# A change to a kernel

A Trainium2 kernel in raw Bass. Each change is traced through the code before it is run; then its result is given, and at the end why.

## The inputs

From the reference program:

~~~python
D_MODEL = 2048
BATCH = 1
SEQ = 256
DEPTH = 2
CHUNK = 64
N_META = 16
N_MIXERS = 2
N_MLA = (DEPTH + N_MIXERS - 1) // N_MIXERS
N_LRU = DEPTH // N_MIXERS
MLA_HEADS = 16
Q_LORA = 512
KV_LORA = 512
QK_NOPE = 128
QK_ROPE = 64
V_HEAD = 128
ROPE_THETA = 10000.0
Q_BLOCK = 128
D_RNN = D_MODEL
RNN_BLOCKS = 16
RNN_BW = D_RNN // RNN_BLOCKS
CONV_W = 4
LRU_C = 8.0
D_FF = -(-8 * D_MODEL // (3 * 256)) * 256
RMS_EPS = 1e-6
NEG_BIG = -1e30
HEAD_DIM = 64
HALF_DIM = HEAD_DIM // 2
N_MIXERS_2 = 4
N_HEADS_PER_MIXER = 8
MIX_WIDTH = N_MIXERS_2 * N_HEADS_PER_MIXER * HEAD_DIM
IN_COLS = 4 * MIX_WIDTH + N_HEADS_PER_MIXER
N_QK_NORMED = 3
DILATED_SEGMENTS = ((128, 1), (512, 4), (2048, 16))
MOBA_BLOCK = 256
MOBA_TOPK = 3
MOBA_Q_CHUNK = 64
NEG = -1e30
SCALE = HEAD_DIM ** -0.5
_drawn_inputs = setup_inputs
def setup_inputs(seed=0):
    out = dict(first_inputs(seed))
    for name, value in second_inputs(seed + 1).items():
        if name != "x":
            out[name + "_2"] = value
    return out
def setup_inputs(seed=0):
    import zlib
    import numpy as np
    out = dict(_drawn_inputs(seed))
    spreads = {}
    factors = {'norm_mix': 4.079,
     'mla_q_norm': 8.0,
     'mla_kv_norm': 8.0,
     'lru_b_gate_a': 8.0,
     'lru_b_gate_x': 8.0,
     'norm_gain_2': 4.891,
     'q_norm_gain_2': 8.0,
     'k_norm_gain_2': 8.0}
    for name, (base, spread) in spreads.items():
        noise = np.random.default_rng([zlib.crc32(name.encode()), seed]).standard_normal(out[name].shape)
        drawn = base * np.exp(spread * noise) if base else spread * noise
        out[name] = __import__('jax').numpy.asarray(drawn.astype(out[name].dtype))
    for name, factor in factors.items():
        out[name] = (out[name] * factor).astype(out[name].dtype)
    return out
~~~

## The kernel

This version passes the check below. Parts that the changes do not touch are left out, as marked.

~~~python
from contextlib import ExitStack
import concourse.bass as bass
import numpy as np
from concourse import mybir
F32 = mybir.dt.float32
F32R = mybir.dt.float32r
ALU = mybir.AluOpType
ACT = mybir.ActivationFunctionType
X = mybir.AxisListType.X
P = 128
D = 2048
KD = D // P
META = 16
SEQ = 256
T = META + SEQ
EPS = 1e-6
NEG = -1e30
CHUNK = 64
Q_LORA = 512
KV_LORA = 512
# ... lines 21 to 25 left out
VH = 128
# ... lines 27 to 35 left out
RAW = 4
SLOT = 11 * 256
# ... lines 38 to 77 left out
    for q0, _, keys in QT:
# ... lines 79 to 94 left out
def build(nc, xT, vecs, tables, wf, mla_w_in, mla_w_uq, mla_w_ukv, mla_w_o, lru_w_in, lru_y_gates,
          lru_w_o, ffn_w_gu, ffn_w_down, w_in_2, w_out_2, outT):
    VC, NV = vector_columns()
    TC, NT = table_columns()
    with ExitStack() as ctx:
        sems = {}
        def sem(name):
            sems[name] = ctx.enter_context(nc.semaphore(name))
            return sems[name]
        def sb(name, shape, dt=F32, stack=ctx):
            return stack.enter_context(nc.sbuf_tensor(name, shape, dt))
        h = sb("h", [P, KD, T])
        x_hi = sb("x_hi", [P, KD, T], F32R)
        x_lo = sb("x_lo", [P, KD, T], F32R)
        raw = sb("raw", [P, RAW, SLOT])
        w_hi = sb("w_hi", [P, 2, SLOT], F32R)
        w_lo = sb("w_lo", [P, 2, SLOT], F32R)
        tab = sb("tab", [P, NT])
# ... lines 113 to 115 left out
        rstd = sb("rstd", [P, T])
        ones = sb("ones", [P, P])
        xn = sb("xn", [P, 4, T])
        with ExitStack() as s:
            c_hi = sb("c_hi", [P, 2 * NC_LORA, T], F32R, s)
            c_lo = sb("c_lo", [P, 2 * NC_LORA, T], F32R, s)
# ... lines 122 to 127 stand in the diff
            kn = sb("kn", [P, 2, T], F32, s)
            vT = sb("vT", [P, T], F32, s)
            vv = sb("vv", [P, 2, 3, VH], F32, s)
            r1 = sb("r1", [P, T], F32, s)
            r2 = sb("r2", [P, T], F32, s)
# ... lines 133 to 167 left out
        ps = ctx.enter_context(nc.psum_tensor("ps", [P, 8, 512], F32))
        def tb(name, rows=slice(0, P)):
            a, b = TC[name]
            return tab[rows, a:b]
        def vc(name, i=0, n=1):
            if isinstance(i, int):
# ... lines 174 to 179 stand in the diff
        pair_free = [sem("pair0_free"), sem("pair1_free")]
        tables_in = sem("tables_in")
        ones_made = sem("ones_made")
        vecs_in = sem("vecs_in")
        x_in = [sem(f"x_in{i}") for i in range(4)]
# ... lines 185 to 187 left out
        ss_made = sem("ss_made")
        ln_made = sem("ln_made")
        rstd_made = sem("rstd_made")
        xn_made = sem("xn_made")
        xhi_made = sem("xhi_made")
# ... lines 193 to 198 stand in the diff
        qn_made = sem("qn_made")
        qr_out = sem("qr_out")
        q_rot = sem("q_rot")
        r1_made = sem("r1_made")
        qr_made = sem("qr_made")
# ... lines 204 to 276 left out
        def after(place, turns, slots=4, blocks=1):
            return Place(place.n + turns * slots, place.p[0] + turns * blocks, place.p[1] + turns * blocks)
        IN = Place(0, 0, 0)
# ... lines 280 to 294 left out
        class Norm:
            def __init__(self, sq0, a0, n0, x0, hi0):
                self.sq0, self.a0, self.n0, self.x0, self.hi0 = sq0, a0, n0, x0, hi0
            def next(self, chunks, split=True, scaled=True):
# ... lines 299 to 305 stand in the diff
        N_FFN1 = N_MIX1.next(KD, scaled=False)
        N_FIN = N_FFN1.next(KD, scaled=False)
        N_B2 = N_FIN.next(KD, False)
        def unit_kind(u):
# ... lines 310 to 315 left out
        def cols(w, k0, kn, col, n=256):
            v = w.rearrange("(k p) n -> p k n", p=P)[:, k0:k0 + kn, :]
            return v[:, :, col:col + n] if isinstance(col, int) else v[:, :, bass.ds(col, n)]
        def slot_view(t, i, kn, n):
            return t[:, i, 0:kn * n].rearrange("p (k n) -> p k n", k=kn)
        def chunk_at(t, c):
            return t[:, c, :] if isinstance(c, int) else t[:, bass.ds(c, 1), :].rearrange("p o t -> p (o t)")
        W8 = 8 * 256
# ... lines 324 to 327 left out
        def _(sp):
            def load(n, rn, src, kn, width, first=False):
                if not first:
                    sp.wait_ge(lo_made, n - RAW + 1 + 4 * rn)
# ... lines 332 to 343 stand in the diff
            with sp.Fori(0, HEADS // 2) as r:
                for i in range(2):
                    load(HEAD.n + 2 * i, r, cols(mla_w_uq, 0, 4, (2 * r + i) * QK, QK), 4, QK)
                    load(HEAD.n + 2 * i + 1, r, cols(mla_w_ukv, 0, 4, (2 * r + i) * 256, 256), 4, 256)
            def square(place, w):
                with sp.Fori(0, 4) as r:
                    for i in range(4):
                        load(place.n + i, r, cols(w, 8 * (i // 2), 8, 512 * r + 256 * (i % 2)), 8, 256)
            def ffn(f):
                for half in range(2):
                    with sp.Fori(0, FT) as r:
# ... lines 355 to 375 left out
            sp.wait_ge(slot_done, B2.n)
            sp.dma_start(wf_raw[:].rearrange("p a b -> p (a b)"), wf).then_inc(wf_in, 16)
            with sp.Fori(0, 2) as layer:
                with sp.Fori(0, UNITS) as u:
                    for part in range(2):
                        for i in range(4):
                            src = w2[:, bass.ds(KD * layer + 8 * (i // 2), 8),
                                     bass.ds(MIX * (2 * part + i % 2) + 256 * u, 256)]
                            load(B2.n + 4 * part + i, 2 * u + LT * layer, src, 8, 256)
                with sp.Fori(0, 4) as r:
                    for i in range(4):
                        src = wo2[:, bass.ds(KD * layer + 8 * (i // 2), 8), bass.ds(512 * r + 256 * (i % 2), 256)]
                        load(B2.n + 8 * UNITS + i, r + LT * layer, src, 8, 256)
            end = after(B2, 2 * LT)
            sp.wait_ge(pair_free[0], end.p[0])
            sp.wait_ge(pair_free[1], end.p[1])
            sp.dma_start(outT.rearrange("(k p) t -> p k t", p=P), h[:, :, META:T]).then_inc(out_done, 16)
            sp.wait_ge(out_done, 16)
        @block.tensor
# ... lines 395 to 403 stand in the diff
                        for i, (w, a) in enumerate(((hi, a_hi), (hi, a_lo), (lo, a_hi))):
                            if moving_weights:
                                l, r = a[:, k0 + k, c], w[:, k, :]
                            else:
                                l, r = w[:, k, c], a[:, k0 + k, :]
                            mm = pe.matmul(out, l, r, start=first and k == 0 and i == 0,
                                           stop=last and k == kn - 1 and i == 2)
                if more:
                    mm = more()
                mm.then_inc(slot_done, 1)
            def bank(b, n=T, rows=slice(0, P)):
                return ps[rows, b, 0:n]
            def pair_wait(x, count):
                if not isinstance(count, int) or count > 0:
                    pe.wait_ge(pair_free[x], count)
            def turn(place, rn, rp, kn, a_hi, a_lo, tokens, at_chunk=None, behind=None, values=False,
                     more=None):
                for i in range(4):
                    x, last = i % 2, i >= 2
                    if not last:
                        pair_wait(x, place.p[x] + rp)
                    moving = values and x == 0
                    use_slot(place.n + i, rn, kn, 256, kn * last, a_hi, a_lo,
                             [(bank(2 * x + m, 256 if moving else tokens), slice(P * m, P * m + P)) for m in range(2)],
                             not last, last, moving, at_chunk if x == 0 else None, (more or {}).get(i))
                    if behind and i in behind:
                        behind[i]()
            def turns(place, count, kn, a_hi, a_lo, tokens, at_chunk=None, behind=None, add=0):
                turn(place, add, add, kn, a_hi, a_lo, tokens, at_chunk, behind)
                with pe.Fori(1, count) as r:
                    turn(place, r + add, r + add, kn, a_hi, a_lo, tokens)
            def sum_squares(nm, blocks, tokens, b=4, sym=0):
                pe.wait_ge(acc_made, nm.a0 + blocks + 1 + 9 * sym)
                for i in range(2):
                    mm = pe.matmul(bank(b, tokens), ones[:], acc[:, i, 0:tokens], start=i == 0, stop=i == 1)
                mm.then_inc(ss_made, 1)
            def normed(nm, sym=0):
                def at_chunk(k):
# ... lines 442 to 458 stand in the diff
                pair_wait(0, HEAD.p[0] + hs + 2 * r)
                use_slot(HEAD.n + 2 * hs, r, 4, QK, 0, *cq,
                         [(bank(0), slice(0, P)), (bank(1), slice(ROPE, QK))], True, True)
                if hs == 0:
                    pe.wait_ge(x_ready, N_KV.hi0 + NC_LORA)
                pair_wait(1, HEAD.p[1] + hs + 2 * r)
                n = HEAD.n + 2 * hs + 1
                pe.wait_ge(lo_made, n + 1 + 4 * r)
                hi, lo = slot_view(w_hi, n % 2, 4, 256), slot_view(w_lo, n % 2, 4, 256)
                passes = ((hi, ck[0]), (hi, ck[1]), (lo, ck[0]))
                for k in range(4):
                    for i, (w, a) in enumerate(passes):
# ... lines 471 to 477 stand in the diff
                mm.then_inc(slot_done, 1)
            def turn_values(hs, r):
                pe.wait_ge(vt_out, hs + 1 + 2 * r)
                for tt in range(3):
                    tn = min(P, T - P * tt)
                    mm = pe.transpose(ps[0:tn, 3, VH * tt:VH * tt + VH], vT[:, P * tt:P * tt + tn], tb("ident"))
                mm.then_inc(v_turned, 1)
            def scores(hs, r):
                u = hs % 2
                if hs == 0:
                    pe.wait_ge(kr_made, 1)
                pe.wait_ge(qr_made, hs + 1 + 2 * r)
                pe.wait_ge(kn_out, hs + 1 + 2 * r)
# ... lines 491 to 497 stand in the diff
                pe.wait_ge(mp_made, hs + 1 + 2 * r)
                idn = TC["ident"][0]
                for i, (q0, row, keys) in enumerate(QT):
                    a, b = QV[i]
                    rows = slice(row, row + b - a)
                    base = (0, 128, 384)[i]
                    for kt in range(-(-keys // P)):
                        n = min(P, keys - P * kt)
                        out = (ps[0:n, 6, a:b], ps[0:n, 6, T + a - 80:T + b - 80], ps[0:n, 7, 384:448])[kt]
                        mm = pe.transpose(out, ms[rows, base + P * kt:base + P * kt + n],
                                          tab[rows, idn + row:idn + row + b - a])
                mm.then_inc(mpt_made, 1)
            def values(hs, r):
                u = hs % 2
                pe.wait_ge(mpt_out, hs + 1 + 2 * r)
                pe.wait_ge(pair_free[1], HEAD.p[1] + hs + 1 + 2 * r)
# ... lines 514 to 523 left out
            pe.wait_ge(x_ready, N_Q.hi0 + NC_LORA)
# ... lines 525 to 545 left out
            def lru_turn(r, at_chunk=None):
                turn(LRU, LRT * r, LRT * r, 8, xh, xl, T, at_chunk,
                     {1: lambda: sum_squares(N_MIX1, 8, T)} if at_chunk else None)
                def gates(x):
# ... lines 550 to 552 left out
                    for c in range(2):
                        pe.wait_ge(xc_ready, 2 * x + c + 1 + 4 * r)
                        for g in range(2):
                            at = slice(W8 + P * (2 * c + g), W8 + P * (2 * c + g + 1))
                            hi, lo = w_hi[:, n % 2, at], w_lo[:, n % 2, at]
                            for i, (w, a) in enumerate(((hi, xc_hi), (hi, xc_lo), (lo, xc_hi))):
                                mm = pe.matmul(bank(4 + 2 * c + g), w, a[:, 2 * x + c, :], start=i == 0, stop=i == 2)
# ... lines 560 to 574 left out
            with pe.Fori(0, 2) as layer:
                def scores2(u):
# ... lines 577 to 581 left out
                    for hd in range(4):
                        rows = slice(64 * (hd % 2), 64 * (hd % 2) + 64)
                        q, k = qk[rows, hd // 2, :], qk[rows, 2 + hd // 2, :]
                        if m == 1:
                            pe.matmul(ps[:, 4 + hd, 0:256], k[:, 0:P], q, start=True, stop=True)
                            mm = pe.matmul(ps[:, 4 + hd, 256:384], k[:, P:256], q[:, P:256], start=True, stop=True)
# ... lines 588 to 590 left out
                        mm = pe.matmul(low, q[:, 0:P], k[:, 0:P], start=True, stop=not forget)
# ... lines 592 to 596 left out
                        mm = pe.matmul(high, q[:, P:256], k, start=True, stop=not forget)
                        if forget:
                            pe.matmul(high[:, 0:P], of(0), tb("upto8"), start=False, stop=False)
                            pe.matmul(high[:, P:256], of(0), tb("ones8"), start=False, stop=False)
                            mm = pe.matmul(high[:, P:256], of(1), tb("upto8"), start=False, stop=True)
                    mm.then_inc(s_made, 1)
                def turn_probs2(u):
                    if unit_kind(u)[0] == 1:
                        pe.wait_ge(sp_made, before(u, STICK) + 1 + 2 * layer)
                        for hd in range(4):
# ... lines 607 to 609 left out
                            mm = pe.matmul(ps[:, 4 + hd, 256:384], tb("after"), w[:, 256:384], start=True, stop=True)
                        mm.then_inc(after_made, 1)
                    else:
                        pe.wait_ge(p_made, 2 * (before(u, NORMED) + 1 + PER_LAYER[NORMED] * layer))
                        for hd in range(4):
                            for a in (0, 128, 256):
                                mm = pe.transpose(ps[:, 4 + hd, a:a + P], s2[:, hd, a:a + P], tb("ident"))
                        mm.then_inc(pt_made, 1)
                def values2(u):
                    pe.wait_ge(pt_ready, 2 * (u + 1 + UNITS * layer))
                    for hd in range(4):
# ... lines 621 to 624 left out
                        mm = pe.matmul(out[:, P:256], v2[:, 1, vh], p2[:, hd, 256:384], start=False, stop=True)
                    mm.then_inc(o_made, 1)
                def head_squares(u):
                    if unit_kind(u)[1]:
                        pe.wait_ge(sq2_made, before(u, NORMED) + 1 + PER_LAYER[NORMED] * layer)
                        for x in range(2):
                            mm = pe.matmul(ps[:, 5 + x, :], tb("pairs"),
                                           t1[:, 2 * x:2 * x + 2, :].rearrange("p a t -> p (a t)"), start=True, stop=True)
                        mm.then_inc(ss2_made, 1)
                def rotate(u):
                    if unit_kind(u)[2]:
                        pe.wait_ge(y2_made, before(u, ROTATED) + 1 + PER_LAYER[ROTATED] * layer)
                        for x in range(2):
                            mm = pe.matmul(ps[:, 6 + x, :], tb("swap"),
# ... lines 639 to 642 left out
                for u in range(UNITS):
                    place = after(B2, 2 * u)
                    turn(place, rl, rl, 8, xh2, xl2, SEQ, normed(N_B2, layer) if u == 0 else None)
                    if u == 0:
# ... lines 647 to 649 left out
                        for k in range(1, KD):
                            pe.matmul(ps[0:8, 7, 0:SEQ], wf_hl[:, k, 0:8], xl2[:, k, :], start=False, stop=False)
                            mm = pe.matmul(ps[0:16, 7, 0:SEQ], wf_hl[:, k, :], xh2[:, k, :], start=False, stop=k == KD - 1)
# ... lines 653 to 655 left out
                    def turn_forget():
                        pe.wait_ge(fT_made, 1 + layer)
                        for tt in range(2):
                            for part in range(2):
                                mm = pe.matmul(ps[:, 4, 8 * tt:8 * tt + 8], fT[:, P * tt:P * tt + P],
# ... lines 661 to 675 left out
                    behind = {0: behind_first, 2: lambda u=u: rotate(u)}
# ... lines 677 to 689 left out
        def _(act):
            def hi(n, rn, width):
                act.wait_ge(landed[n % RAW], 16 * (n // RAW + 1) + 16 * rn)
                if n >= 2:
                    act.wait_ge(slot_done, n - 1 + 4 * rn)
                act.activation(w_hi[:, n % 2, 0:width], raw[:, n % RAW, 0:width], ACT.Copy).then_inc(hi_made, 1)
            def square(nm, src, b, tokens, sym=0):
                if b >= 2:
                    act.wait_ge(acc_made, nm.a0 + b + 9 * sym)
                act.activation(sq[:, b % 2, :, 0:tokens], src, ACT.Square).then_inc(sq_made, 1)
            def rsqrt(nm, width, tokens, b=4, sym=0):
                act.wait_ge(ss_made, nm.n0 + 1 + sym)
                act.activation(rstd[:, 0:tokens], ps[:, b, 0:tokens], ACT.Ln, bias=EPS, scale=1.0 / width).then_inc(ln_made, 1)
                act.wait_ge(ln_made, nm.n0 + 1 + sym)
                act.activation(rstd[:, 0:tokens], rstd[:, 0:tokens], ACT.Exp, scale=-0.5).then_inc(rstd_made, 1)
            def upper(nm, chunks, to, tokens, sym=0, behind=None):
                for c in range(chunks):
                    act.wait_ge(xn_made, nm.x0 + c + 1 + 16 * sym)
                    act.activation(to[:, c, 0:tokens], xn[:, c % 4, 0:tokens], ACT.Copy).then_inc(xhi_made, 1)
                    if behind:
                        behind(c)
            def split(src, blocks, tokens):
                for b in blocks:
                    act.activation(x_hi[:, 2 * b:2 * b + 2, 0:tokens], src[:, 2 * b:2 * b + 2, :], ACT.Copy).then_inc(sp_hi, 1)
# ... lines 714 to 716 left out
            def turn(place, rn, width, read_out, tail, before_last=None):
                hi(place.n + 2, rn, width)
                if before_last:
                    before_last()
                hi(place.n + 3, rn, width)
                if tail:
                    hi(place.n + 4, rn, tail)
                read_out(0)
                if tail:
                    hi(place.n + 5, rn, tail)
                read_out(1)
            def nothing(x):
                pass
            def turns(place, count, width, read_out=lambda r: nothing, tail=None, add=0, begin=0):
                with act.Fori(begin, count - 1) as r:
                    turn(place, r + add, width, read_out(r), width)
                turn(place, count - 1 + add, width, read_out(count - 1), tail)
            def squares_of(place, nm, tokens, add=0, sym=0):
                def of(r):
                    def one(x):
                        act.wait_ge(pair_free[x], place.p[x] + 1 + r + add)
                        act.activation(sq[:, x, :, 0:tokens], h[:, bass.ds(4 * r + 2 * x, 2), T - tokens:T],
# ... lines 739 to 750 stand in the diff
                    src = ps[:, 2 * x:2 * x + 2, 0:T]
                    act.activation(cr[:, 4 * t + 2 * x:4 * t + 2 * x + 2, :], src, ACT.Copy)
                    act.wait_ge(acc_made, nm.a0 + 1)
                    act.activation(sq[:, x, :, :], src, ACT.Square).then_inc(sq_made, 1)
# ... lines 755 to 773 stand in the diff
                act.wait_ge(mpt_made, hs + 1 + 2 * r)
                act.activation(mpt[:, 0:464], ps[:, 6, 0:464], ACT.Copy)
                act.activation(mpt[0:16, 464:528], ps[0:16, 7, 384:448], ACT.Copy).then_inc(mpt_out, 1)
            def exps(hs, r):
                act.wait_ge(ms_max, hs + 1 + 2 * r)
                for i, (a, b) in enumerate(((0, 128), (128, 384), (384, 656))):
                    e = act.activation(ms[:, a:b], ms[:, a:b], ACT.Exp, bias=mstat[:, 0, i:i + 1], accum_out=mstat[:, 1, i:i + 1])
                e.then_inc(ms_exp, 1)
            def head_result(hs, r):
                act.wait_ge(mo_made, hs + 1 + 2 * r)
                dst = chunk_at(x_hi, hs if isinstance(r, int) else 2 * r + hs)
                act.activation(dst, ps[:, 7, 0:T], ACT.Copy).then_inc(mo_hi, 1)
            def head_step(hs, r, widths=(4 * QK, 4 * 256)):
                u = hs % 2
                hi(HEAD.n + 2 * hs + 2, r, widths[0])
                act.wait_ge(slot_done, HEAD.n + 2 * hs + 1 + 4 * r)
                act.activation(qn[:, u, :], ps[:, 0, 0:T], ACT.Copy).then_inc(qn_made, 1)
                act.wait_ge(kn_done, hs + 1 + 2 * r)
                act.activation(kn[:, u, :], ps[:, 2, 0:T], ACT.Copy).then_inc(kn_out, 1)
                hi(HEAD.n + 2 * hs + 3, r, widths[1])
                act.wait_ge(slot_done, HEAD.n + 2 * hs + 2 + 4 * r)
                act.activation(vT[:], ps[:, 3, 0:T], ACT.Copy).then_inc(vt_out, 1)
# ... lines 796 to 798 left out
                act.activation(vv[:, u, 0:2, :], ps[:, 3, 0:2 * VH].rearrange("p (a v) -> p a v", a=2), ACT.Copy)
                act.activation(vv[0:16, u, 2, :], ps[0:16, 3, 2 * VH:3 * VH], ACT.Copy).then_inc(pair_free[1], 1)
# ... lines 801 to 805 left out
                head_step(1, r)
                head_step(2, r)
            head_step(HEADS - 1, 0, (W8, W8))
            hi(WO.n + 2, 0, W8)
# ... lines 810 to 818 stand in the diff
                    turn(place, r, width, squares(r), width)
                hi(place.n + 2, 3, width)
                hi(place.n + 3, 3, width)
                scaled_upper(nm, range(8), gain, tokens)
# ... lines 823 to 825 left out
                scaled_upper(nm, range(8, 12), gain, tokens)
                squares(3)(1)
                scaled_upper(nm, range(12, 16), gain, tokens)
# ... lines 829 to 836 left out
            def ffn(f, nm, tokens, next_norm, next_gain):
                for half in range(2):
                    place = up_place(f, half)
                    base = FT * (2 * f + half)
                    def read_out(r):
                        def one(x):
                            if x == 0:
                                act.wait_ge(pair_free[0], place.p[0] + r + 1)
                                act.activation(sil[:, :, 0:tokens], sil[:, :, 0:tokens], ACT.Silu).then_inc(sil_made, 1)
                            else:
                                act.wait_ge(gated_made, base + r + 1)
                                act.activation(hid_hi[:, bass.ds(2 * r, 2), 0:tokens], gated[:, :, 0:tokens],
                                               ACT.Copy).then_inc(hidhi_made, 1)
# ... lines 850 to 869 left out
            def gate_functions(r, chunks):
                act.wait_ge(sig_made, 4 * r + chunks[-1] + 1)
                for c in chunks:
                    k = 4 * r + c
                    for to, row in ((la, 1), (lb, 2), (lt, 3)):
                        e = act.activation(to[:, c, :], lr[:, c, :], ACT.Tanh if row == 3 else ACT.Exp,
                                           scale=lvec[:, row, k:k + 1] if isinstance(k, int) else lvec[:, row, bass.ds(k, 1)])
# ... lines 877 to 885 left out
            def lru_turn(r, first, before_tail=None):
# ... lines 887 to 891 left out
                def sigmoids(x):
                    act.wait_ge(slot_done, LRU.n + 4 + x + 3 + 4 * rn)
                    for c in (2 * x, 2 * x + 1):
                        for g, to in enumerate((lr, li)):
                            s = act.activation(to[:, c, :], ps[:, 4 + 2 * (c % 2) + g, 0:T], ACT.Sigmoid,
                                               bias=vc(("b_ga", "b_gx")[g], c + 4 * r))
# ... lines 898 to 954 left out
            with act.Fori(0, 2) as layer:
# ... lines 956 to 960 left out
                def exps2(u):
# ... lines 962 to 969 left out
                    for hd in range(4):
                        for i, (a, b) in enumerate(((0, 128), (128, 384))):
                            e = act.activation(s2[:, hd, a:b], s2[:, hd, a:b], ACT.Exp,
                                               bias=st2[:, 0, 4 * i + hd:4 * i + hd + 1],
# ... lines 974 to 982 left out
                for u in range(UNITS):
# ... lines 984 to 1012 left out
                    def values_gates(x):
                        act.wait_ge(slot_done, n + 4 + x + 3 + 4 * rl)
                        if x == 0:
                            act.activation(v2[:], ps[:, 0:2, 0:256], ACT.Copy).then_inc(pair_free[0], 1)
                        else:
                            if u > 0:
                                act.wait_ge(y_made, u + UNITS * layer)
                            act.activation(g2[:], ps[:, 2:4, 0:SEQ], ACT.Silu).then_inc(pair_free[1], 1)
# ... lines 1021 to 1038 left out
        def _(dve):
            def lo(n, rn, width):
                dve.wait_ge(hi_made, n + 1 + 4 * rn)
                dve.tensor_tensor(w_lo[:, n % 2, 0:width], raw[:, n % RAW, 0:width],
                                  w_hi[:, n % 2, 0:width].bitcast(F32), ALU.subtract).then_inc(lo_made, 1)
            def clear(nm, sym=0):
                if nm.n0 > 0:
                    dve.wait_ge(ss_made, nm.n0 + sym)
                dve.memset(acc[:], 0.0).then_inc(acc_made, 1)
            def accumulate(nm, b, tokens, sym=0):
                dve.wait_ge(sq_made, nm.sq0 + b + 1 + 8 * sym)
                dve.wait_ge(acc_made, nm.a0 + b + 1 + 9 * sym)
# ... lines 1051 to 1057 stand in the diff
                                      hi_to[:, c, 0:tokens].bitcast(F32), ALU.subtract).then_inc(x_ready, 1)
                for c in range(chunks):
                    dst = xn[:, c % 4, 0:tokens] if lo_to is not None else src[:, c, :]
                    dve.scalar_tensor_tensor(dst, src[:, c, :], gain(c), rstd[:, 0:tokens],
                                             ALU.mult, ALU.mult).then_inc(xn_made, 1)
                    if lo_to is not None and c > 0:
                        lower(c - 1)
                    if behind:
                        behind(c)
                if lo_to is not None:
                    lower(chunks - 1)
            def split(src, blocks, tokens, count):
                for b in blocks:
                    dve.wait_ge(sp_hi, count + b + 1)
                    dve.tensor_tensor(x_lo[:, 2 * b:2 * b + 2, 0:tokens], src[:, 2 * b:2 * b + 2, :],
                                      x_hi[:, 2 * b:2 * b + 2, 0:tokens].bitcast(F32), ALU.subtract).then_inc(sp_ready, 1)
# ... lines 1074 to 1076 left out
            def turn(place, rn, width, read_out, tail):
                lo(place.n + 2, rn, width)
                lo(place.n + 3, rn, width)
                if tail:
                    lo(place.n + 4, rn, tail)
                read_out(0)
                if tail:
                    lo(place.n + 5, rn, tail)
                read_out(1)
# ... lines 1086 to 1089 left out
            def add_residual(place, tokens, nm=None, add=0, sym=0):
                def of(r):
                    def one(x):
# ... lines 1093 to 1095 left out
                        if nm is not None and not (isinstance(r, int) and r == 0 and x == 0):
                            b = 2 * r + x - 1
                            dve.wait_ge(sq_made, b + (nm.sq0 + 1) + 8 * sym)
                            dve.wait_ge(acc_made, b + (nm.a0 + 1) + 9 * sym)
                            dve.tensor_tensor(acc[:, :, 0:tokens], acc[:, :, 0:tokens],
                                              sq[:, 1 - x, :, 0:tokens], ALU.add).then_inc(acc_made, 1)
# ... lines 1102 to 1111 left out
            def into_norm(place, width, nm, gain, tokens, begin=0):
                ro = add_residual(place, tokens, nm)
                def scaled_lower(chunks):
                    for c in chunks:
                        dve.wait_ge(xhi_made, nm.hi0 + c + 1)
                        dve.scalar_tensor_tensor(x_lo[:, c, 0:tokens], h[:, c, T - tokens:T], gain(c),
                                                 x_hi[:, c, 0:tokens].bitcast(F32), ALU.mult, ALU.subtract).then_inc(x_ready, 1)
# ... lines 1119 to 1127 left out
                lo(place.n + 5, 3, W8)
                ro(3)(1)
                scaled_lower(range(8, 12))
                accumulate(nm, 7, tokens)
                scaled_lower(range(12, 16))
# ... lines 1133 to 1150 stand in the diff
                accumulate(N_KV, x, T)
# ... lines 1152 to 1157 stand in the diff
            top = slice(64, P)
            dve.wait_ge(tables_in, 16)
            cosq, sinq = tb("cos", top), tb("sin", top)
            dve.wait_ge(pair_free[0], 3)
            dve.tensor_tensor(r1[top, :], kr_raw[top, :], cosq, ALU.mult).then_inc(kr_part, 1)
            dve.wait_ge(kr_rot, 1)
            dve.tensor_tensor(r2[top, :], ps[top, 6, 0:T], sinq, ALU.mult).then_inc(kr_part, 1)
            dve.wait_ge(kr_part, 2)
            dve.tensor_tensor(kr[top, :], r1[top, :], r2[top, :], ALU.add).then_inc(kr_made, 1)
            def head_result(hs, r):
                dve.wait_ge(mo_hi, hs + 1 + 2 * r)
                k = hs if isinstance(r, int) else 2 * r + hs
                dve.tensor_tensor(chunk_at(x_lo, k), ps[:, 7, 0:T], chunk_at(x_hi, k).bitcast(F32),
                                  ALU.subtract).then_inc(mo_ready, 1)
            def head_step(hs, r, widths=(4 * QK, 4 * 256)):
                dve.wait_ge(slot_done, HEAD.n + 2 * hs + 1 + 4 * r)
                dve.tensor_copy(qr_raw[top, :], ps[top, 1, 0:T]).then_inc(qr_out, 1)
                dve.wait_ge(qr_out, hs + 1 + 2 * r)
                dve.tensor_tensor(r1[top, :], qr_raw[top, :], cosq, ALU.mult).then_inc(r1_made, 1)
                lo(HEAD.n + 2 * hs + 2, r, widths[0])
                dve.wait_ge(q_rot, hs + 1 + 2 * r)
                dve.wait_ge(qn_made, hs + 1 + 2 * r)
                dve.tensor_tensor(r2[top, :], ps[top, 1, 0:T], sinq, ALU.mult).then_inc(pair_free[0], 1)
                dve.wait_ge(pair_free[0], HEAD.p[0] + hs + 1 + 2 * r)
                dve.wait_ge(r1_made, hs + 1 + 2 * r)
                dve.tensor_tensor(qr[top, :], r1[top, :], r2[top, :], ALU.add).then_inc(qr_made, 1)
# ... lines 1184 to 1188 left out
                dve.scalar_tensor_tensor(ms[:, AB:AB + T], ps[:, 5, 0:T], MLA_SCALE, tab[:, ma + AB:ma + AB + T],
                                         ALU.mult, ALU.add).then_inc(ms_masked, 1)
# ... lines 1191 to 1216 left out
            def ffn_gain(f):
                return lambda c: vc("norm_ffn", KD * f + c)
            into_norm(WO, W8, N_FFN0, ffn_gain(0), T, 1)
            def ffn(f, nm, tokens, next_norm, next_gain):
                for half in range(2):
                    place = up_place(f, half)
                    base = FT * (2 * f + half)
                    def read_out(r):
# ... lines 1225 to 1231 stand in the diff
                            dve.wait_ge(slot_done, place.n + 4 + 4 * r)
                            dve.tensor_tensor(gated[:, :, 0:tokens], ps[:, 2:4, 0:tokens], rms(tokens),
                                              ALU.mult).then_inc(pair_free[1], 1)
                            dve.wait_ge(pair_free[1], place.p[1] + 1 + r)
                            dve.wait_ge(sil_made, base + 1 + r)
# ... lines 1237 to 1240 left out
                            dve.tensor_tensor(hid_lo[:, at, 0:tokens], gated[:, :, 0:tokens],
                                              hid_hi[:, at, 0:tokens].bitcast(F32), ALU.subtract).then_inc(hid_ready, 1)
# ... lines 1243 to 1256 left out
            def factors():
# ... lines 1258 to 1263 left out
                e, s, s_s, sp = (lvec[:, i, :] for i in (1, 2, 4, 5))
# ... lines 1265 to 1278 left out
                dve.tensor_scalar(lvec[:, 3, :], sp, LRU_C, None, ALU.mult).then_inc(lvec_chain, 1)
            def scan_arguments(r):
                dve.wait_ge(abt_made, 2 + 2 * r)
                dve.tensor_tensor(xc[:], xc[:], li[:], ALU.mult)
                dve.scalar_tensor_tensor(lb[:], lb[:], 1.0, lt[:], ALU.add, ALU.mult).then_inc(arg_made, 1)
            def scans(r):
# ... lines 1285 to 1287 left out
                for c in range(4):
                    dve.tensor_tensor_scan(xc[:, c, :], la[:, c, :], lb[:, c, :], 0.0,
                                           ALU.mult, ALU.add).then_inc(scan_step, 1)
# ... lines 1291 to 1293 left out
                    two = yb[:, bass.ds(4 * r + 2 * i, 2), :]
                    dve.tensor_tensor(two, two, xc[:, 2 * i:2 * i + 2, META:T], ALU.mult).then_inc(lru_out, 1)
            def lru_turn(r, first, before_tail=None):
                rn = LRT * r
# ... lines 1298 to 1304 stand in the diff
                    dve.wait_ge(pair_free[x], LRU.p[x] + 1 + rn)
                    for w in range(CONV):
                        for c in range(2):
                            chunk = 2 * x + c
                            src, dst = xb[:, chunk, w:w + T], xc[:, chunk, :]
                            wv = vc("conv_w", KD * w + chunk + 4 * r)
                            if w == 0:
                                i = dve.tensor_scalar(dst, src, wv, vc("conv_b", chunk + 4 * r), ALU.mult, ALU.add)
# ... lines 1313 to 1316 left out
                def conv_lower(x):
                    for c in (2 * x, 2 * x + 1):
                        dve.wait_ge(xch_made, c + 1 + 4 * r)
                        dve.tensor_tensor(xc_lo[:, c, :], xc[:, c, :], xc_hi[:, c, :].bitcast(F32),
                                          ALU.subtract).then_inc(xc_ready, 1)
# ... lines 1322 to 1376 left out
            with dve.Fori(0, 2) as layer:
# ... lines 1378 to 1441 left out
                for u in range(UNITS):
# ... lines 1443 to 1462 left out
                    else:
                        dve.wait_ge(f_turned, 1 + layer)
                        bias = vec[:, bass.ds(VC["fb2"] + 8 * layer, 8)].unsqueeze(1).broadcast_to([P, 2, 8])
# ... lines 1466 to 1550 left out
~~~

## The check

Each version is built for the chip and then run in the instruction-level simulator with its race detector on. The run must end, and the outputs must be finite and agree with the reference within bounds. A version can fail by a data race, a semaphore race, a deadlock, NaN or inf, wrong values, a read of memory that it has not written, or a refusal by the build. The simulator fills memory that was never written with NaN and refuses most reads of bytes that still belong to an earlier tile. The race detector takes semaphore waits and drains, with what follows from them, as order. Queue order serves between TensorE's matmuls and transposes, except in the row-tile case below; on another engine it does not order a compute instruction's write after an earlier compute instruction's read, whatever the distance. It also counts as data races, when nothing orders them, two engines on one PSUM bank and 32-partition quadrant, reads included; two matmuls from different row tiles of one tiling mode into one bank and quadrant; and two Pool instructions in which different Q7 cores both read or both write the same 16 partitions, the cores being counted from each operand's start partition. A wait on an engine's compute instruction covers its earlier compute instructions. Most reads of SBUF or PSUM bytes last written under another tensor's name are refused, padding included.

## Change 1, to the kernel above

~~~diff
--- before.py
+++ after.py
@@ -122,6 +122,9 @@
             cr = sb("cr", [P, 2 * NC_LORA, T], F32, s)
             kr_raw = sb("kr_raw", [P, T], F32, s)
             kr = sb("kr", [P, T], F32, s)
+            rmix = sb("rmix", [P, T], F32, s)
+            eps_r = sb("eps_r", [P, T], F32, s)
+            mean_eps = sb("mean_eps", [P, T], F32, s)
             qn = sb("qn", [P, 2, T], F32, s)
             qr_raw = sb("qr_raw", [P, T], F32, s)
             qr = sb("qr", [P, T], F32, s)
@@ -174,6 +177,11 @@
                 return vec[:, VC[name] + i:VC[name] + i + n]
             return vec[:, bass.ds(VC[name] + i, n)]
         landed = [sem(f"landed{i}") for i in range(RAW)]
+        first_in = sem("first_in")
+        first_hi = sem("first_hi")
+        first_lo = sem("first_lo")
+        rmix_made = sem("rmix_made")
+        eps_added = sem("eps_added")
         hi_made = sem("hi_made")
         lo_made = sem("lo_made")
         slot_done = sem("slot_done")
@@ -193,6 +201,7 @@
         x_ready = sem("x_ready")
         sp_hi = sem("sp_hi")
         sp_ready = sem("sp_ready")
+        rope_padded = sem("rope_padded")
         kr_rot = sem("kr_rot")
         kr_part = sem("kr_part")
         kr_made = sem("kr_made")
@@ -299,7 +308,7 @@
                 b = chunks // 2
                 return Norm(self.sq0 + b, self.a0 + b + 1, self.n0 + 1, self.x0 + chunks * scaled, self.hi0 + chunks * split)
         N_MIX0 = Norm(0, 0, 0, 0, 0)
-        N_Q = N_MIX0.next(KD)
+        N_Q = N_MIX0.next(KD, scaled=False)
         N_KV = N_Q.next(NC_LORA)
         N_FFN0 = N_KV.next(NC_LORA)
         N_MIX1 = N_FFN0.next(KD, scaled=False)
@@ -332,12 +341,20 @@
                 sp.dma_start(slot_view(raw, n % RAW, kn, width), src).then_inc(landed[n % RAW], 16)
             def latents(t):
                 for i in range(4):
-                    load(4 * t + i, 0, cols(mla_w_in, 8 * (i // 2), 8, 512 * t + 256 * (i % 2)), 8, 256, t == 0)
+                    load(4 * t + i, 0, cols(mla_w_in, 8 * (i // 2), 8, 512 * t + 256 * (i % 2)), 8, 256)
             xv = xT.rearrange("(k p) t -> p k t", p=P)
-            for i in range(4):
+            def tokens_in(i):
                 sp.dma_start(h[:, 4 * i:4 * i + 4, :], xv[:, 4 * i:4 * i + 4, :]).then_inc(x_in[i], 16)
+            tokens_in(0)
             sp.dma_start(vec[:], vecs).then_inc(vecs_in, 16)
-            latents(0)
+            sp.dma_start(slot_view(raw, 0, 8, 256)[:, 0:4, :], cols(mla_w_in, 0, 4, 0)).then_inc(first_in, 16)
+            sp.dma_start(slot_view(raw, 0, 8, 256)[:, 4:8, :], cols(mla_w_in, 4, 4, 0)).then_inc(landed[0], 16)
+            tokens_in(1)
+            load(1, 0, cols(mla_w_in, 0, 8, 256), 8, 256, True)
+            tokens_in(2)
+            load(2, 0, cols(mla_w_in, 8, 8, 0), 8, 256, True)
+            tokens_in(3)
+            load(3, 0, cols(mla_w_in, 8, 8, 256), 8, 256, True)
             sp.dma_start(tab[:], tables).then_inc(tables_in, 16)
             latents(1)
             load(8, 0, cols(mla_w_in, 0, KD, Q_LORA + KV_LORA - ROPE, P), KD, P)
@@ -395,9 +412,12 @@
         def _(pe):
             def use_slot(n, rn, kn, width, k0, a_hi, a_lo, outs, first, last, moving_weights=False, at_chunk=None,
                          more=None):
-                pe.wait_ge(lo_made, n + 1 + 4 * rn)
+                if n != IN.n:
+                    pe.wait_ge(lo_made, n + 1 + 4 * rn)
                 hi, lo = slot_view(w_hi, n % 2, kn, width), slot_view(w_lo, n % 2, kn, width)
                 for k in range(kn):
+                    if n == IN.n and k % 4 == 0:
+                        pe.wait_ge((first_lo, lo_made)[k // 4], 1)
                     if at_chunk is not None:
                         at_chunk(k0 + k)
                     for out, c in outs:
@@ -442,17 +462,18 @@
                     pe.wait_ge(x_ready, nm.hi0 + k + 1 + 16 * sym)
                 return at_chunk
             xh, xl = x_hi[:, :, :], x_lo[:, :, :]
-            swap_top = tab[64:P, TC["swap"][0]:TC["swap"][1]]
+            swap = tb("swap")
             pe.wait_ge(ones_made, 1)
-            sum_squares(N_MIX0, 8, T)
             turn(IN, 0, 0, 8, xh, xl, T, normed(N_MIX0))
+            sum_squares(N_MIX0, 8, T, 6)
             turn(Place(4, 1, 1), 0, 0, 8, xh, xl, T, behind={1: lambda: sum_squares(N_Q, 2, T, 4)})
             pe.wait_ge(pair_free[0], 2)
             use_slot(8, 0, KD, P, 0, xh, xl, [(bank(0), slice(0, P))], True, True)
             sum_squares(N_KV, 2, T, 5)
             pe.wait_ge(tables_in, 16)
+            pe.wait_ge(rope_padded, 4)
             pe.wait_ge(pair_free[0], 3)
-            pe.matmul(bank(6), swap_top, kr_raw[64:P, :], start=True, stop=True).then_inc(kr_rot, 1)
+            pe.matmul(bank(6), swap, kr_raw[:], start=True, stop=True).then_inc(kr_rot, 1)
             cq = (c_hi[:, 0:NC_LORA, :], c_lo[:, 0:NC_LORA, :])
             ck = (c_hi[:, NC_LORA:, :], c_lo[:, NC_LORA:, :])
             def project(hs, r):
@@ -471,7 +492,7 @@
                         mm = pe.matmul(bank(2), w[:, k, 0:P], a[:, k, :], start=k == 0 and i == 0, stop=k == 3 and i == 2)
                 mm.then_inc(kn_done, 1)
                 pe.wait_ge(qr_out, hs + 1 + 2 * r)
-                pe.matmul(bank(1), swap_top, qr_raw[64:P, :], start=True, stop=True).then_inc(q_rot, 1)
+                pe.matmul(bank(1), swap, qr_raw[:], start=True, stop=True).then_inc(q_rot, 1)
                 for k in range(4):
                     for i, (w, a) in enumerate(passes):
                         mm = pe.matmul(bank(3), w[:, k, P:2 * P], a[:, k, :], start=k == 0 and i == 0, stop=k == 3 and i == 2)
@@ -491,7 +512,7 @@
                 for i, (q0, _, keys) in enumerate(QT):
                     out = (ps[:, 4, 0:128], ps[:, 4, 128:384], ps[:, 5, 0:T])[i]
                     pe.matmul(out, qn[:, u, q0:q0 + P], kn[:, u, 0:keys], start=True, stop=False)
-                    mm = pe.matmul(out, qr[64:P, q0:q0 + P], kr[64:P, 0:keys], start=False, stop=True)
+                    mm = pe.matmul(out, qr[:, q0:q0 + P], kr[:, 0:keys], start=False, stop=True)
                 mm.then_inc(ms_made, 1)
             def turn_probs(hs, r):
                 pe.wait_ge(mo_ready, hs + 1 + 2 * r)
@@ -739,12 +760,30 @@
                                        ACT.Square).then_inc(sq_made, 1)
                     return one
                 return of
-            for b in range(8):
-                act.wait_ge(x_in[b // 2], 16)
+            def scaled_upper(nm, chunks, gain, tokens):
+                for c in chunks:
+                    act.activation(x_hi[:, c, 0:tokens], h[:, c, T - tokens:T], ACT.Copy, scale=gain(c)).then_inc(xhi_made, 1)
+            def mix_gain(c):
+                return vc("norm_mix", c)
+            act.wait_ge(vecs_in, 16)
+            act.wait_ge(x_in[0], 16)
+            scaled_upper(N_MIX0, range(4), mix_gain, T)
+            act.wait_ge(first_in, 16)
+            act.activation(w_hi[:, 0, 0:W8 // 2], raw[:, 0, 0:W8 // 2], ACT.Copy).then_inc(first_hi, 1)
+            act.wait_ge(landed[0], 16)
+            act.activation(w_hi[:, 0, W8 // 2:W8], raw[:, 0, W8 // 2:W8], ACT.Copy).then_inc(hi_made, 1)
+            act.wait_ge(x_in[1], 16)
+            scaled_upper(N_MIX0, range(4, 8), mix_gain, T)
+            hi(1, 0, W8)
+            for b in range(4):
                 square(N_MIX0, h[:, 2 * b:2 * b + 2, :], b, T)
-            rsqrt(N_MIX0, D, T)
-            hi(0, 0, W8)
-            upper(N_MIX0, KD, x_hi, T, behind=lambda c: hi(1, 0, W8) if c == 4 else None)
+            act.wait_ge(x_in[2], 16)
+            scaled_upper(N_MIX0, range(8, 12), mix_gain, T)
+            hi(2, 0, W8)
+            act.wait_ge(x_in[3], 16)
+            scaled_upper(N_MIX0, range(12, 16), mix_gain, T)
+            for b in range(4, 8):
+                square(N_MIX0, h[:, 2 * b:2 * b + 2, :], b, T)
             for t, nm in enumerate((N_Q, N_KV)):
                 def latents(x):
                     act.wait_ge(slot_done, 4 * t + x + 3)
@@ -755,19 +794,30 @@
                     act.wait_ge(sq_made, nm.sq0 + x + 1)
                     act.sem_inc(pair_free[x], 1)
                 if t == 0:
-                    turn(IN, 0, W8, latents, W8)
+                    hi(3, 0, W8)
+                    hi(4, 0, W8)
+                    latents(0)
+                    hi(5, 0, W8)
+                    latents(1)
+                    act.wait_ge(ss_made, N_MIX0.n0 + 1)
+                    act.activation(rmix[:], ps[:, 6, 0:T], ACT.Ln, bias=EPS, scale=1.0 / D).then_inc(ln_made, 1)
+                    act.wait_ge(ln_made, N_MIX0.n0 + 1)
+                    act.activation(rmix[:], rmix[:], ACT.Exp, scale=-0.5).then_inc(rmix_made, 1)
                 else:
                     hi(6, 0, W8)
                     hi(7, 0, W8)
                     hi(8, 0, KD * P)
                     latents(0)
                     latents(1)
-            rsqrt(N_Q, Q_LORA, T, 4)
+            def latent_rsqrt(nm):
+                act.wait_ge(eps_added, nm.n0)
+                act.activation(rstd[:], mean_eps[:], ACT.Ln).then_inc(ln_made, 1)
+                act.wait_ge(ln_made, nm.n0 + 1)
+                act.activation(rstd[:], rstd[:], ACT.Exp, scale=-0.5).then_inc(rstd_made, 1)
+            latent_rsqrt(N_Q)
             upper(N_Q, NC_LORA, c_hi[:, 0:NC_LORA, :], T)
             hi(HEAD.n, 0, 4 * QK)
-            act.wait_ge(slot_done, 9)
-            act.activation(kr_raw[64:P, :], ps[64:P, 0, 0:T], ACT.Copy).then_inc(pair_free[0], 1)
-            rsqrt(N_KV, KV_LORA, T, 5)
+            latent_rsqrt(N_KV)
             upper(N_KV, NC_LORA, c_hi[:, NC_LORA:, :], T)
             hi(HEAD.n + 1, 0, 4 * 256)
             def probs_out(hs, r):
@@ -810,9 +860,6 @@
             probs_out(HEADS - 1, 0)
             hi(WO.n + 3, 0, W8)
             head_result(HEADS - 1, 0)
-            def scaled_upper(nm, chunks, gain, tokens):
-                for c in chunks:
-                    act.activation(x_hi[:, c, 0:tokens], h[:, c, T - tokens:T], ACT.Copy, scale=gain(c)).then_inc(xhi_made, 1)
             def into_norm(place, width, nm, gain, tokens, begin=0):
                 squares = squares_of(place, nm, tokens)
                 with act.Fori(begin, 3) as r:
@@ -1051,7 +1098,7 @@
                 dve.tensor_tensor(acc[:, :, 0:tokens], acc[:, :, 0:tokens],
                                   sq[:, b % 2, :, 0:tokens], ALU.add).then_inc(acc_made, 1)
             def norm(nm, src, chunks, gain, hi_to, lo_to, tokens, sym=0, behind=None):
-                dve.wait_ge(rstd_made, nm.n0 + 1 + sym)
+                dve.wait_ge(rstd_made, nm.n0 + sym)
                 def lower(c):
                     dve.wait_ge(xhi_made, nm.hi0 + c + 1 + 16 * sym)
                     dve.tensor_tensor(lo_to[:, c, 0:tokens], xn[:, c % 4, 0:tokens],
@@ -1133,18 +1180,46 @@
             def rms(tokens):
                 return rstd[:, 0:tokens].unsqueeze(1).broadcast_to([P, 2, tokens])
             dve.memset(ones[:], 1.0).then_inc(ones_made, 1)
+            for t in (kr_raw, kr, qr_raw, qr):
+                dve.memset(t[0:64, :], 0.0).then_inc(rope_padded, 1)
             clear(N_MIX0)
-            for b in range(8):
-                accumulate(N_MIX0, b, T)
-            lo(0, 0, W8)
             dve.sem_inc(mo_ready, 1)
             dve.wait_ge(vecs_in, 16)
-            norm(N_MIX0, h, KD, lambda c: vc("norm_mix", c), x_hi, x_lo, T,
-                 behind=lambda c: lo(1, 0, W8) if c == 4 else None)
+            def mix_lower(chunks):
+                for c in chunks:
+                    dve.wait_ge(xhi_made, c + 1)
+                    dve.scalar_tensor_tensor(x_lo[:, c, :], h[:, c, :], vc("norm_mix", c), x_hi[:, c, :].bitcast(F32),
+                                             ALU.mult, ALU.subtract).then_inc(x_ready, 1)
+            mix_lower(range(4))
+            dve.wait_ge(first_hi, 1)
+            dve.tensor_tensor(w_lo[:, 0, 0:W8 // 2], raw[:, 0, 0:W8 // 2], w_hi[:, 0, 0:W8 // 2].bitcast(F32),
+                              ALU.subtract).then_inc(first_lo, 1)
+            dve.wait_ge(hi_made, 1)
+            dve.tensor_tensor(w_lo[:, 0, W8 // 2:W8], raw[:, 0, W8 // 2:W8], w_hi[:, 0, W8 // 2:W8].bitcast(F32),
+                              ALU.subtract).then_inc(lo_made, 1)
+            mix_lower(range(4, 8))
+            lo(1, 0, W8)
+            for b in range(4):
+                accumulate(N_MIX0, b, T)
+            mix_lower(range(8, 12))
+            lo(2, 0, W8)
+            mix_lower(range(12, 16))
+            for b in range(4, 8):
+                accumulate(N_MIX0, b, T)
+            lo(3, 0, W8)
             clear(N_Q)
-            turn(IN, 0, W8, lambda x: accumulate(N_Q, x, T), W8)
+            dve.tensor_scalar(eps_r[:], ps[:, 6, 0:T], EPS / D, EPS * EPS, ALU.mult, ALU.add)
+            lo(4, 0, W8)
+            accumulate(N_Q, 0, T)
+            lo(5, 0, W8)
+            accumulate(N_Q, 1, T)
             lo(6, 0, W8)
             clear(N_KV)
+            def latent_mean(nm, b):
+                dve.wait_ge(ss_made, nm.n0 + 1)
+                dve.scalar_tensor_tensor(mean_eps[:], ps[:, b, 0:T], 1.0 / Q_LORA, eps_r[:],
+                                         ALU.mult, ALU.add).then_inc(eps_added, 1)
+            latent_mean(N_Q, 4)
             lo(7, 0, W8)
             lo(8, 0, KD * P)
             for x in range(2):
@@ -1152,6 +1227,10 @@
             norm(N_Q, cr[:, 0:NC_LORA, :], NC_LORA, lambda c: vc("q_norm", c),
                  c_hi[:, 0:NC_LORA, :], c_lo[:, 0:NC_LORA, :], T)
             lo(HEAD.n, 0, 4 * QK)
+            dve.wait_ge(slot_done, 9)
+            dve.wait_ge(rmix_made, 1)
+            dve.tensor_tensor(kr_raw[64:P, :], ps[64:P, 0, 0:T], rmix[64:P, :], ALU.mult).then_inc(pair_free[0], 1)
+            latent_mean(N_KV, 5)
             norm(N_KV, cr[:, NC_LORA:, :], NC_LORA, lambda c: vc("kv_norm", c),
                  c_hi[:, NC_LORA:, :], c_lo[:, NC_LORA:, :], T)
             lo(HEAD.n + 1, 0, 4 * 256)
@@ -1225,7 +1304,7 @@
                         def one(x):
                             if x == 0:
                                 dve.wait_ge(slot_done, place.n + 3 + 4 * r)
-                                dve.wait_ge(rstd_made, nm.n0 + 1)
+                                dve.wait_ge(rstd_made, nm.n0)
                                 dve.tensor_tensor(sil[:, :, 0:tokens], ps[:, 0:2, 0:tokens], rms(tokens),
                                                   ALU.mult).then_inc(pair_free[0], 1)
                                 return
@@ -1298,7 +1377,7 @@
                 def x_half(x):
                     dve.wait_ge(slot_done, LRU.n + x + 3 + 4 * rn)
                     if first:
-                        dve.wait_ge(rstd_made, N_MIX1.n0 + 1)
+                        dve.wait_ge(rstd_made, N_MIX1.n0)
                     dve.tensor_tensor(xb[:, 2 * x:2 * x + 2, CONV - 1:], ps[:, 2 * x:2 * x + 2, 0:T], rms(T),
                                       ALU.mult).then_inc(pair_free[x], 1)
                 def conv(x):
~~~

### Trace

1. The hunks in order.
- New SBUF tensors `rmix`, `eps_r`, `mean_eps`, [P,T] fp32, about 3.2 KiB per partition.
- New semaphores `first_in`, `first_hi`, `first_lo`, `rmix_made`, `eps_added`, `rope_padded`.
- `N_Q = N_MIX0.next(KD, scaled=False)`: `x0` no longer advances by 16.
- SP: token loads interleaved with weight loads; slot 0 comes in two halves (`first_in`, `landed[0]`).
- PE `use_slot`: slot 0 waits per half. `sum_squares(N_MIX0, 8, T, 6)` moves after the first turn, into bank 6. Swap and score matmuls use all 128 rows.
- ACT: unnormalised `x_hi`; `rmix` from `ps[:, 6]`; `latent_rsqrt` from `mean_eps`; the `kr_raw` copy is removed.
- DVE: pad memsets, `mix_lower`, `eps_r` from `ps[:, 6]`, `latent_mean`, `kr_raw` from bank 0 times `rmix`; printed `rstd_made` waits drop by one.

2. Norm counters. N_MIX0 = (0,0,0,0,0). With b = 8, N_Q has sq0 8, a0 9, n0 1, x0 0, hi0 16. `project` slices 4 chunks, so NC_LORA = 4 and N_KV has sq0 10, a0 12, n0 2, x0 4, hi0 20. `xn_made` is no longer raised for N_MIX0, so x0 = 0 agrees with `upper` waiting `xn_made >= c + 1`. `xhi_made` and `x_ready` each get 16 from `scaled_upper` and `mix_lower`, matching hi0 = 16.

3. `rstd_made` and `ln_made`. N_MIX0 now raises `rmix_made` instead, so N_Q's rstd is increment 1 and `norm` waits `nm.n0` = 1; N_KV waits 2; later norms shift by one likewise. `ln_made` still gets one per norm: 1 for rmix, 2 for N_Q (`nm.n0 + 1`), 3 for N_KV. Any `rstd_made` wait inside the omitted lines cannot be checked.

4. Slot 0 in halves. `first_in` 16 releases the first `w_hi` half, `first_hi` the first `w_lo` half, `first_lo` PE at k = 0. The second half raises `landed[0]` to 16, `hi_made` to 1, `lo_made` to 1, which PE takes at k = 4. `load(4)` waits `lo_made >= 1`, which covers both DVE halves and, through `hi_made`, both ACT reads of `raw[:, 0]`. `hi(4)` waits `landed[0] >= 32`. Counts agree.

5. Can the opening deadlock? PE slot 0 needs `x_ready` 1..8, which need `x_in[0..1]` only. Squares b = 2, 3 wait `acc_made >= 2, 3`; DVE supplies these after `lo(1)`, whose `hi(1)` precedes the squares. `hi(2)` waits `slot_done >= 1`, available. Slot 2 needs `lo_made >= 3` and `x_ready` 9..16: 13..16 come after `lo(2)` and after ACT's `hi(2)`, no cycle. `hi(3)` waits `slot_done >= 2`. `sum_squares` waits `acc_made >= 9` (clear plus 8), all before `lo(3)`. `clear(N_Q)` waits `ss_made >= 1`, raised after slot 3, which needs `lo(3)`, issued earlier. ACT `latents(0)` waits `acc_made >= 10`, that clear. Progress is assured here.

6. Bank 6 now has two readers. Writer: `sum_squares(N_MIX0, 8, T, 6)`, raising `ss_made` to 1. DVE reads it in `dve.tensor_scalar(eps_r[:], ps[:, 6, 0:T], ...)`, behind the `ss_made >= 1` wait in `clear(N_Q)`; the read follows the write. ACT reads it in `act.activation(rmix[:], ps[:, 6, 0:T], ACT.Ln, ...)`, behind its own `ss_made >= 1`. Both cover all four quadrants. The Trainium skill, "PSUM — Partial Sum Buffer", states that a ScalarE read and a VectorE read on one bank and quadrant collide, and the check counts that pair. Is one ordered before the other?

7. ACT before DVE? The `eps_r` instruction waits on nothing from ACT later than `hi(3)` (through `lo(3)`); the Ln comes well after that. No order that way. DVE before ACT? The `eps_r` instruction carries no `then_inc`, so ACT must wait, directly or through another engine, on a later DVE instruction. DVE order: memset of `acc` (`acc_made` 10), `eps_r`, `lo(4)` (`lo_made` 5), `accumulate(N_Q, 0)` (`acc_made` 11). ACT's waits before the Ln:
- `hi(4)`: `slot_done >= 3`; slot 2 needed `lo_made >= 3`.
- `latents(0)`: `slot_done >= 3`, `acc_made >= 10` (the memset, which precedes `eps_r`), `sq_made >= 9`.
- `hi(5)`: `landed[1] >= 32`, loaded after `lo_made >= 2`; `slot_done >= 4`; slot 3 needed `lo_made >= 4`.
- `latents(1)`: `slot_done >= 4`, `acc_made >= 10`, `sq_made >= 10`.
- `ss_made >= 1`: PE waited `acc_made >= 9`.
The line or two of `latents` between the hunks are not printed. Among the printed waits the latest DVE instruction reached is the memset, one before `eps_r`. Neither `lo_made >= 5` nor `acc_made >= 11` is reached. The two reads of bank 6 are unordered.

8. Later write of bank 6. The swap matmul waits `pair_free[0] >= 3`, raised by the DVE `kr_raw` instruction, which follows `eps_r` on DVE and waited `rmix_made`. Both reads are therefore finished before the overwrite.

9. `eps_r` to `latent_mean(N_Q, 4)`. Same engine, read after write. `accumulate(N_Q, 1)` waits `acc_made >= 11`, an increment by a later DVE instruction than `eps_r`, which covers it. `ss_made >= 2` covers bank 4. In `latent_mean(N_KV, 5)`, is `mean_eps` overwritten before ACT read it? `norm(N_Q)` waited `rstd_made >= 1`, after that Ln, so no. `rstd` rewritten by `latent_rsqrt(N_KV)` waits `eps_added >= 2`, raised after `norm(N_Q)`'s reads on DVE. Closed by that wait.

10. Padding. Rows 0:64 of `kr_raw`, `kr`, `qr_raw`, `qr` are zeroed under their own names; PE waits `rope_padded >= 4` before the first full-row matmul, and all later ones follow it. Zero rows add nothing provided `tb("swap")` rows 0:64 are finite; `rotate` already uses the full table. Bank 0: DVE's `kr_raw` read waits `slot_done >= 9`; ACT's earlier read preceded `pair_free[0]` = 2, which PE awaited before slot 8.

11. Arithmetic. With r² = 1/(ss/D + EPS), r·rsqrt(r²m + EPS) = rsqrt(m + EPS/r²), and EPS/r² = ss·EPS/D + EPS², which is `eps_r`. Q_LORA = KV_LORA = 512, so one scale serves both. `kr_raw` takes `rmix` directly. Each new DVE instruction has one PSUM input, and the `kr_raw` operands all start at partition 64.

12. Weighing. Counts, progress, padding and arithmetic close. The space total cannot be formed, so a refusal for 3.2 KiB more is possible but unsupported. The two reads of bank 6, by `eps_r` on DVE and the `rmix` Ln on ACT, have no ordering chain in the printed waits, whatever the schedule. The version is expected to fail on that PSUM bank conflict, reported as a data race.

Verdict before the run: it fails with a data race (chance of passing: 7 in 100).

### Result

The version failed with a data race.

~~~text
PsumBankConflict: PSUM bank conflict (core 0): Activation READ(ps) and the earlier DVE READ(ps) both use PSUM bank 6, partitions 0-31, and nothing orders them: the earlier instruction is DVE instruction #37 and engine Activation is only synchronized with DVE instructions through #36.
Prior Instruction I-14083 : DVE TensorScalarPtr out=[dt.float32@eps_r_set:[[272, 128], [1, 272]]] in=[dt.float32@ps_set+3072:[[4096, 128], [1, 272]], 0.00000000048828125, 0.000000000001] op0=AluOpType.mult reverse0=False op1=AluOpType.add reverse1=False apply_transpose=False is_tensor_scalar_addr=False is_scalar_tensor_tensor=False is_tensor_tensor_scan=False negate_second_output=False 
Current Instruction I-11758 : ACT Activation wait:S[ss_made]>=1 out=[dt.float32@rmix_set:[[272, 128], [1, 272]]] in=[dt.float32@ps_set+3072:[[4096, 128], [1, 272]], 0.000001, 0.00048828125, 0] func=ActivationFunctionType.Ln  update:S[ln_made]++1
~~~

## Trying a fix

Step 7 found this: Activation's `rmix` Ln and DVE #37, the `eps_r` read, share bank 6. Synchronization through #36 is the `acc_made` 10 memset. ACT must wait on a later DVE instruction; `lo(4)`, raising `lo_made` to 5, comes next. No other printed pair shows this slip.

~~~diff
--- before.py
+++ after.py
@@ -801,4 +801,5 @@
                     latents(1)
                     act.wait_ge(ss_made, N_MIX0.n0 + 1)
+                    act.wait_ge(lo_made, 5)
                     act.activation(rmix[:], ps[:, 6, 0:T], ACT.Ln, bias=EPS, scale=1.0 / D).then_inc(ln_made, 1)
                     act.wait_ge(ln_made, N_MIX0.n0 + 1)
~~~

`lo(4)` follows `eps_r` on DVE, so a wait for its increment covers that read. It needs `hi_made` 5, which ACT raised by `hi(4)` before the wait, so no cycle forms; later `lo_made` increments come from the same queue. Space and counts do not change. The remaining risk is a fault that the early stop hid, most likely an `rstd_made` wait in a left-out line whose count no longer agrees. Chance of passing: 84 in 100.

The patched version passed the check.

The run confirms that ordering the Ln after DVE's `eps_r` read was enough in the simulator; the patched version was not run on a chip. The patch cures the fault. It keeps both bank 6 reads and gives up only their overlap, plus the Ln's overlap with `lo(4)`, one DVE instruction more than needed. Waiting on `acc_made` 11, from `accumulate(N_Q, 0)`, would serve too, with more order. The try says that ACT must wait on a later DVE instruction; that is too narrow, since an increment on `eps_r` itself would serve as well.

## Why change 1 failed

The deciding rule comes from the check's terms and from the Trainium skill, "PSUM — Partial Sum Buffer": two engines may not use one bank and quadrant at once, even when both only read. Before the change, only ACT's `rsqrt` read the mixing norm's sums, so no second reader needed ordering. By the same page, a chip is harmed if the two reads overlap in time: it raises a collision error and the colliding readers mostly get wrong data (not run).

The trace in hindsight. The forecast before the first run was right, and steps 6 and 7 decided it. Step 7 is wrong on one point that does not touch its conclusion: it says that the lines of `latents` between the hunks are not printed. All four are in the kernel listing, and their only wait is `act.wait_ge(acc_made, nm.a0 + 1)`, which the step's list already has, so the missing order could be shown from the code alone. Step 5 says that `x_ready` 1..8 need `x_in[0..1]` only; ACT also waits on `vecs_in`, `first_in` and `landed[0]` before it has made those chunks, but the loads that raise these wait on nothing, so progress holds. Step 11 should say at most one PSUM input, since the `mix_lower` instructions and the pad memsets have none. Step 3 left unprinted `rstd_made` waits open and step 12 left the space total open. The build accepted the space, and the patched version changes none of the counters, padding or arithmetic, so its pass settles those doubts in the simulator only.

To carry over. When a change gives one PSUM bank and quadrant readers on both ScalarE and VectorE, check that one reader waits, directly or through a chain, on the other's instruction or on a later compute instruction or explicit drain of the same engine; both waiting on the matmul's semaphore does not keep them apart.
